# A change to a kernel

A Trainium2 kernel in Tile for eight cores. Each change is traced through the code before it is run; then its result is given, and at the end why.

## The inputs

From the reference program:

~~~python
D_MODEL = 1024
BATCH = 1
SEQ = 512
DEPTH = 2
N_A_LAYERS = DEPTH // 2
N_B_LAYERS = DEPTH - N_A_LAYERS
EPS = 1e-6
GLA_HEADS = 4
GLA_DK = D_MODEL // 2
GLA_DV = D_MODEL
GLA_HK = GLA_DK // GLA_HEADS
GLA_HV = GLA_DV // GLA_HEADS
GLA_GATE_RANK = 16
GLA_GATE_NORM = 16.0
GLA_CHUNK = 64
GLA_IN = 2 * GLA_DK + 2 * GLA_DV + GLA_GATE_RANK
FOX_HD = 64
FOX_HEADS = D_MODEL // FOX_HD
FOX_QBLOCK = 128
FOX_FGATE_BIAS = 2.0
PEER_HEADS = 8
PEER_NKEYS = 128
PEER_EXPERTS = PEER_NKEYS * PEER_NKEYS
PEER_TOPK = 16
PEER_DQ = 256
PEER_TOKBLOCK = 128
kernel_name = "yoco_gla_fox_peer_adaln"
F32 = jnp.float32
_drawn_inputs = setup_float32
def setup_float32(seed: int = 0) -> dict:
    key = jax.random.key(0)
    ks = jax.random.split(key, 21)
    def nrm(k, shape, scale):
        return jax.random.normal(k, shape, F32) * scale
    NA, NB, D = N_A_LAYERS, N_B_LAYERS, D_MODEL
    return {
        'x': nrm(ks[0], (BATCH, SEQ, D), 1.0),
        'c': nrm(ks[1], (BATCH, D), 1.0),
        'mod_w': nrm(ks[2], (DEPTH, D, 6 * D), 0.5 * D ** -0.5),
        'mod_b': nrm(ks[3], (DEPTH, 6 * D), 0.02),
        'gla_w_in': nrm(ks[4], (NA, D, GLA_IN), D ** -0.5),
        'gla_w_gate2': nrm(ks[5], (NA, GLA_GATE_RANK, GLA_DK), GLA_GATE_RANK ** -0.5),
        'gla_b_gate': nrm(ks[6], (NA, GLA_DK), 0.02),
        'gla_o_norm': 1.0 + nrm(ks[7], (NA, GLA_HV), 0.02),
        'gla_w_out': nrm(ks[8], (NA, GLA_DV, D), GLA_DV ** -0.5),
        'kv_mod_w': nrm(ks[9], (D, 2 * D), 0.5 * D ** -0.5),
        'kv_mod_b': nrm(ks[10], (2 * D,), 0.02),
        'fox_w_kvf': nrm(ks[11], (D, 2 * D + FOX_HEADS), D ** -0.5),
        'fox_b_f': FOX_FGATE_BIAS + nrm(ks[12], (FOX_HEADS,), 0.1),
        'fox_k_norm': 1.0 + nrm(ks[13], (FOX_HD,), 0.02),
        'fox_w_qg': nrm(ks[14], (NB, D, 2 * D), D ** -0.5),
        'fox_q_norm': 1.0 + nrm(ks[15], (NB, FOX_HD), 0.02),
        'fox_w_out': nrm(ks[16], (NB, D, D), D ** -0.5),
        'peer_w_q': nrm(ks[17], (DEPTH, D, PEER_HEADS * PEER_DQ), D ** -0.5),
        'peer_sub_keys': nrm(ks[18], (DEPTH, PEER_HEADS, 2, PEER_NKEYS, PEER_DQ // 2), (PEER_DQ // 2) ** -0.5),
        'peer_u': nrm(ks[19], (DEPTH, PEER_EXPERTS, D), D ** -0.5),
        'peer_v': nrm(ks[20], (DEPTH, PEER_EXPERTS, D), PEER_HEADS ** -0.5),
    }
def setup_float32(seed=0):
    import zlib
    import numpy as np
    out = dict(_drawn_inputs(seed))
    spreads = {}
    factors = {'gla_b_gate': 4.718,
     'gla_o_norm': 3.425,
     'kv_mod_b': 5.52,
     'fox_b_f': 49.448,
     'fox_k_norm': 8.0,
     'fox_q_norm': 8.0}
    for name, (base, spread) in spreads.items():
        noise = np.random.default_rng([zlib.crc32(name.encode()), seed]).standard_normal(out[name].shape)
        drawn = base * np.exp(spread * noise) if base else spread * noise
        out[name] = jnp.asarray(drawn.astype(out[name].dtype))
    for name, factor in factors.items():
        out[name] = (out[name] * factor).astype(out[name].dtype)
    return out
def setup_inputs():
    return {k: jnp.asarray(v).astype(jnp.bfloat16) for k, v in setup_float32(0).items()}
~~~

## The kernel

This version passes the check below. Parts that the changes do not touch are left out, as marked.

~~~python
from concourse import mybir
import concourse.bass as bass
import concourse.tile as tile
from concourse.kernels.custom_comms.mesh import (
    tile_mesh_alltoall_device,
    tile_mesh_allgather_device,
    tile_mesh_einops_device,
)
GROUPS = [list(range(8))]
BF = mybir.dt.bfloat16
F32 = mybir.dt.float32
I32 = mybir.dt.int32
A = mybir.AluOpType
AF = mybir.ActivationFunctionType
AX = mybir.AxisListType
EPS = 1e-6
ALL8 = ("core_a", "core_b", "hbm")
TB = 16
NB = 64 // TB
LOGEXP = "natural_log_exp_and_others"
def input_shard_spec():
    return {
        "peer_u": (None, ALL8, None),
        "peer_v": (None, ALL8, None),
# ... lines 25 to 30 left out
    }
def kernel(tc, ins, outs):
    nc = tc.nc
    pid = nc.partition_id()
    V, S, PE, PL = nc.vector, nc.scalar, nc.tensor, nc.gpsimd
    def a2a(o, i, stream=None):
        tile_mesh_alltoall_device(tc, o, i, replica_groups=GROUPS, stream=stream)
    def ag(o, i, stream=None):
        tile_mesh_allgather_device(tc, o, i, "R p f -> S p R f", replica_groups=GROUPS, stream=stream)
    with (
        tc.sbuf_pool(name="c", bufs=1) as C,
        tc.sbuf_pool(name="w", bufs=1) as W,
        tc.sbuf_pool(name="s", bufs=10) as SP,
# ... lines 44 to 56 stand in the diff
        S.preload_act_table_set(LOGEXP)
        c8 = C.tile([8, 128], BF, name="c8")
# ... lines 59 to 93 stand in the diff
        PL.affine_select(out=ident[:], in_=ident[:], compare_op=A.not_equal, fill=1.0, base=0, pattern=[[-1, 128]], channel_multiplier=1)
        tri = C.tile([128, 128], F32, name="tri")
        PL.memset(tri[:], 1.0)
        PL.affine_select(out=tri[:], in_=tri[:], compare_op=A.is_ge, fill=0.0, base=0, pattern=[[1, 128]], channel_multiplier=-1)
        mneg = C.tile([128, 128], BF, name="mneg")
        PL.memset(mneg[:], 0.0)
        PL.affine_select(out=mneg[:], in_=mneg[:], compare_op=A.is_ge, fill=-1e30, base=0, pattern=[[-1, 128]], channel_multiplier=1)
        ones = C.tile([128, 128], BF, name="ones")
        V.memset(ones[:], 1.0)
        bones = C.tile([128, 128], BF, name="bones")
        V.memset(bones[:], 0.0)
        V.memset(bones[0:64, 0:64], 1.0)
        V.memset(bones[64:128, 64:128], 1.0)
        smask = C.tile([128, 4, 128], BF, name="smask")
        V.memset(smask[:], 1.0)
        V.memset(smask[:, :, 0:1], 0.0)
        epst = C.tile([128, 1], F32, name="epst")
        V.memset(epst[:], EPS)
        iot = C.tile([128, 128, TB], BF, name="iot")
        PL.iota(iot[:], pattern=[[1, 128], [0, TB]], base=0, channel_multiplier=0, allow_small_or_imprecise_dtypes=True)
# ... lines 114 to 123 stand in the diff
        t = tp("tp_c")
        PE.transpose(t[:, 0:8], c8[:], ident[0:8, 0:8])
        cT = C.tile([128, 8], BF, name="cT")
        V.tensor_copy(cT[:], t[:, 0:8])
        t = tp("tp_b")
        PE.transpose(t[:, 0:112], mb[:], ident[0:112, 0:112])
        mbT = C.tile([128, 112], F32, name="mbT")
        V.tensor_copy(mbT[:], t[:, 0:112])
        modv = C.tile([128, 112], F32, name="modv")
        msA = C.tile([128, 2], F32, name="msA")
        mrA = C.tile([128, 8, 2], F32, name="mrA")
        p = mm("mpA")
        for j in range(2):
            for k in range(8):
                PE.matmul(p[:, j:j + 1], mwA[:, k, j * 128:(j + 1) * 128], cT[:, k:k + 1], start=(k == 0), stop=(k == 7))
        V.tensor_copy(msA[:], p[:, 0:2])
        ag(mrA[:], msA[:])
        V.tensor_tensor(modv[:, 0:16], mrA[:].rearrange("p a b -> p (a b)"), mbT[:, 0:16], A.add)
# ... lines 142 to 156 stand in the diff
                    PE.transpose(t[:, kk * 512 + i * 128:kk * 512 + (i + 1) * 128], xs[i][:, k * 128:(k + 1) * 128], ident[:])
            for kk in range(2):
                k = k2 * 2 + kk
                if kk == 0:
                    V.tensor_scalar(hT[:, k, :], t[:, kk * 512:(kk + 1) * 512], modv[:, 8 + k:9 + k], modv[:, k:k + 1], A.mult, A.add)
                else:
                    S.activation(hT[:, k, :], t[:, kk * 512:(kk + 1) * 512], AF.Identity, scale=modv[:, 8 + k:9 + k], bias=modv[:, k:k + 1])
        def proj(name, w, c0, c1, rhs):
            p = mm(name)
            for k in range(8):
                PE.matmul(p[0:c1 - c0, :], w[:, k, c0:c1], rhs(k), start=(k == 0), stop=(k == 7))
            return p
        def proj_tok(name, w, c0, lhs):
            p = mm(name)
            for i in range(4):
                for k in range(8):
                    PE.matmul(p[:, i * 128:(i + 1) * 128], lhs(k, i), w[:, k, c0:c0 + 128], start=(k == 0), stop=(k == 7))
            return p
        rh = lambda k: hT[:, k, :]
        pglow = proj("pglow", gw, 512, 528, rh)
        glow = sc("glow", BF)[0:16]
        V.tensor_copy(glow, pglow[0:16, :])
# ... lines 179 to 184 stand in the diff
            S.activation(az, zb, AF.Abs)
            S.activation(az, az, AF.Exp, scale=-1.0)
            S.activation(az, az, AF.Ln, bias=1.0)
            V.scalar_tensor_tensor(az, zb, 0.0, az, A.min, A.subtract)
            return az
        gk = log_sigmoid(zb, "gk")
        bb = SP.tile([128, 512], F32, name="bb", tag="s")
        V.tensor_tensor_scan(bb[:], smask[:].rearrange("p a b -> p (a b)"), gk, 0.0, A.mult, A.add)
        bq = bb[:].rearrange("p (a b) -> p a b", b=32)
        bc = bb[:].rearrange("p (a b) -> p a b", b=128)
        pk = proj("pk", gw, 128, 256, rh)
        pq = proj("pq", gw, 0, 128, rh)
        I16 = 1.0 / 16
        CL = 640.0
        dq = sc("dq")
        V.tensor_tensor(dq.rearrange("p (a b) -> p a b", b=32), bq, bq[:, :, 15:16].to_broadcast([128, 16, 32]), A.subtract)
        V.tensor_scalar(dq, dq, CL, None, A.min)
        S.activation(dq, dq, AF.Exp, scale=I16)
        qe = sc("qe", BF)
        V.scalar_tensor_tensor(qe, pq[:], 128.0 ** -0.5, dq, A.mult, A.mult)
        eb = sc("eb")
        S.activation(eb, bb[:], AF.Exp, scale=I16)
        qb = sc("qb", BF)
        V.scalar_tensor_tensor(qb, pq[:], 128.0 ** -0.5, eb, A.mult, A.mult)
        dl = sc("dl")
        V.tensor_tensor(dl.rearrange("p (a b) -> p a b", b=128), bc, bc[:, :, 127:128].to_broadcast([128, 4, 128]), A.subtract)
        S.activation(dl, dl, AF.Exp, scale=-I16)
        kd = sc("kd", BF)
        V.tensor_tensor(kd, pk[:], dl, A.mult)
# ... lines 214 to 224 stand in the diff
        pk4 = pk[:].rearrange("p (a b) -> p a b", b=128)
        for i in range(4):
            n = 32 * (i + 1)
            V.tensor_tensor(kh[:, :, OFF[i]:OFF[i] + n], dk[:, :, OFF[i]:OFF[i] + n], pk4[:, :, 0:n], A.mult)
        pv = proj_tok("pv", gw, 256, lambda k, i: hT[:, k, i * 128:(i + 1) * 128])
        vs = sc("vs", BF)
        S.copy(vs, pv[:])
        t = tp("tp_kd")
        for c in range(4):
            PE.transpose(t[:, c * 128:(c + 1) * 128], kd[:, c * 128:(c + 1) * 128], ident[:])
        kdT = sc("kdT", BF)
        V.tensor_copy(kdT, t[:, 0:512])
        pu = mm("pu")
        for c in range(3):
            PE.matmul(pu[:, c * 128:(c + 1) * 128], kdT[:, c * 128:(c + 1) * 128], vs[:, c * 128:(c + 1) * 128], start=True, stop=True)
# ... lines 240 to 242 left out
        S.copy(sb[:, 0:128], pu[:, 0:128])
        for c in range(1, 3):
            o = slice(c * 128, (c + 1) * 128)
            V.scalar_tensor_tensor(st[:, o], st[:, (c - 1) * 128:c * 128], dec[:, c, :], pu[:, o], A.mult, A.add)
            V.tensor_copy(sb[:, o], st[:, o])
        pa = mm("pa")
        for c in range(4):
            for i in range(4):
                n = 32 * (i + 1)
                o = c * 128 + i * 32
                PE.matmul(pa[0:n, o:o + 32], kh[:, c, OFF[i]:OFF[i] + n], qe[:, o:o + 32], start=True, stop=True)
        at = sc("at", BF)
        V.memset(at, 0.0)
        at4 = at.rearrange("p (a b) -> p a b", b=128)
        pa4 = pa[:].rearrange("p (a b) -> p a b", b=128)
        for i in range(4):
            n = 32 * (i + 1)
            V.tensor_tensor(at4[0:n, :, i * 32:i * 32 + 32], pa4[0:n, :, i * 32:i * 32 + 32], tri[0:n, i * 32:i * 32 + 32].unsqueeze(1).to_broadcast([n, 4, 32]), A.mult)
        po = mm("po")
        for c in range(4):
            o = slice(c * 128, (c + 1) * 128)
            PE.matmul(po[:, o], vs[:, o], at[:, o], start=True, stop=(c == 0))
            if c:
                PE.matmul(po[:, o], sb[:, (c - 1) * 128:c * 128], qb[:, o], start=False, stop=True)
        pg = proj("pg", gw, 384, 512, rh)
        def sigmoid(src, name, bias=None):
            s_ = sc(name)
            if bias is None:
                V.tensor_scalar(s_, src, -80.0, None, A.max)
            else:
                V.tensor_scalar(s_, src, bias, -80.0, A.add, A.max)
            S.activation(s_, s_, AF.Exp, scale=-1.0)
            V.tensor_scalar(s_, s_, 1.0, None, A.add)
            V.reciprocal(s_, s_)
            return s_
        sg = sigmoid(pg[:], "sg")
        V.scalar_tensor_tensor(sg, pg[:], vecf[:, 1:2], sg, A.mult, A.mult)
        osq = sc("osq", BF)
# ... lines 281 to 301 stand in the diff
            V.tensor_tensor(modv[:, o:o + n].rearrange("p (a b) -> p a b", b=w_), mrB[:, :, a:a + w_], mbT[:, o:o + n].rearrange("p (a b) -> p a b", b=w_), A.add)
        for o in (32, 56, 80, 104):
# ... lines 304 to 309 stand in the diff
        xT = XR.tile([128, 8, 64], F32, name="xT", tag="x")
# ... lines 311 to 318 stand in the diff
            ldw(wq[:], ins["peer_w_q"][l])
            keys = W.tile([128, 2, 128], BF, name="keys", tag="keys")
            nc.sync.dma_start(out=keys[:], in_=ins["peer_sub_keys"][l, 0].rearrange("h n d -> n h d"))
            t = tp("tp_k")
            for h in range(2):
                PE.transpose(t[:, h * 128:(h + 1) * 128], keys[:, h, :], ident[:])
# ... lines 325 to 346 stand in the diff
                for r in range(8):
                    PE.matmul(p[:, k * 64:(k + 1) * 64], wo[:, r, k * 128:(k + 1) * 128], rhs(r), start=(r == 0), stop=(r == 7))
            xn = XR.tile([128, 8, 64], F32, name=name, tag="x")
            V.tensor_tensor(xn[:], p[:].rearrange("p (a b) -> p a b", b=64), mod(g_off), A.mult)
            V.tensor_tensor(xn[:], xn[:], xin[:], A.add)
            return xn
        def rms(xn, name):
            sq = sc("sq" + name, BF)
            S.activation(sq, xn[:].rearrange("p a b -> p (a b)"), AF.Square)
            p = mm("pr" + name)
            for k in range(8):
                PE.matmul(p[:, 0:64], ones[:], sq[:, k * 64:(k + 1) * 64], start=(k == 0), stop=(k == 7))
            r = D.tile([128, 64], F32, name="rstd", tag="rstd")
            S.activation(r[:], p[:, 0:64], AF.Ln, bias=epst[:], scale=1.0 / 1024)
            S.activation(r[:], r[:], AF.Exp, scale=-0.5)
# ... lines 362 to 369 stand in the diff
        S.activation(ghs[:], ghs[:], AF.Ln, bias=epst[:], scale=1.0 / 256)
        S.activation(ghs[:], ghs[:], AF.Exp, scale=-0.5)
        ogn = C.tile([128, 8, 64], BF, name="ogn")
        V.tensor_tensor(
            ogn[:].rearrange("p (h two) t -> p h two t", two=2),
# ... lines 375 to 381 stand in the diff
            V.tensor_tensor(h3, xin[:], rb, A.mult)
            V.tensor_tensor(h3, h3, mod(sc_o), A.mult)
            h2 = D.tile([128, 512], BF, name="h2", tag="h2")
            V.tensor_tensor(h2[:].rearrange("p (a b) -> p a b", b=64), h3, mod(sh_o), A.add)
            ha = W.tile([128, 8, 512], BF, name="ha", tag="hT")
            ag(ha[:], h2[:])
# ... lines 388 to 394 stand in the diff
                if s == 0:
                    S.copy(q, p[:])
# ... lines 397 to 402 stand in the diff
                for i in range(4):
                    PE.matmul(p[:, i * 128:(i + 1) * 128], qs[s][:, i * 128:(i + 1) * 128], kT[:, s, :], start=True, stop=True)
                sx = sc("sx")
                V.scalar_tensor_tensor(sx.bitcast(I32).rearrange("p (a b) -> p a b", b=128), p[:].bitcast(I32).rearrange("p (a b) -> p a b", b=128), -128, ioti[:].unsqueeze(1).to_broadcast([128, 4, 128]), A.bitwise_and, A.bitwise_or)
                sy = sc("sy")
                for i in range(4):
                    sl = slice(i * 128, (i + 1) * 128)
                    V.max(VC[s][:, 0, i, 0:8], sx[:, sl])
                    V.match_replace(sy[:, sl], VC[s][:, 0, i, 0:8], sx[:, sl], -3e38)
# ... lines 412 to 414 left out
                V.tensor_scalar(VC[s][:, 1].rearrange("p a b -> p (a b)"), ci[:], 128.0 if s == 0 else 1.0, None, A.mult)
# ... lines 416 to 420 left out
            for (a0, na, nb) in ((0, 1, 16), (1, 1, 8), (2, 2, 5), (4, 4, 3), (8, 8, 1)):
                o = cd[:, :, off:off + na * nb].rearrange("p g (a b) -> p g a b", b=nb)
                V.tensor_tensor(o, v0_[:, :, a0:a0 + na].unsqueeze(3).to_broadcast([128, 8, na, nb]),
                                v1_[:, :, 0:nb].unsqueeze(2).to_broadcast([128, 8, na, nb]), A.add)
# ... lines 425 to 438 left out
            V.tensor_tensor(td[:], tv[:], tv[:, :, 0:1].to_broadcast([128, 4, 16]), A.subtract)
            S.activation(td[:], td[:], AF.Exp)
# ... lines 441 to 444 left out
            V.tensor_copy(trip[:, :, 0:2, :].rearrange("p i c k -> p c i k"), ii[:])
            zs = C.tile([128, 4], F32, name="zs", tag="zs")
            V.tensor_reduce(zs[:], td[:], axis=AX.X, op=A.add)
            V.reciprocal(zs[:], zs[:])
            V.tensor_tensor(trip[:, :, 2, :], td[:], zs[:].unsqueeze(2).to_broadcast([128, 4, 16]), A.mult)
            t = tp("tp_r")
            for i in range(4):
                PE.transpose(t[0:48, i * 128:(i + 1) * 128], trip[:, i].rearrange("p c k -> p (c k)"), ident[:])
            tT = C.tile([48, 512], BF, name="tT", tag="tT")
# ... lines 454 to 459 stand in the diff
                Pm = Q.tile([128, 128, TB], BF, name="Pm", tag="q")
                Qm = Q.tile([128, 128, TB], BF, name="Qm", tag="q")
                def bc3(c):
                    return rt[:, c, bs].unsqueeze(1).to_broadcast([128, 128, TB])
                V.tensor_tensor(Pm[:], iot[:], bc3(0), A.is_equal)
                V.tensor_tensor(Pm[:], Pm[:], bc3(2), A.mult)
                V.tensor_tensor(Qm[:], iot[:], bc3(1), A.is_equal)
                Gs = Q.tile([128, 8, 16, TB], BF, name="Gs", tag="q")
                for q in range(TB // 4):
                    p = mm("pG")
                    for j in range(4):
                        tt = q * 4 + j
# ... lines 472 to 501 stand in the diff
                            PE.matmul(p[:, kk * 128:(kk + 1) * 128], v[:, il, k * 128:(k + 1) * 128], Wb[:, il, :], start=(il == 0), stop=(il == 15))
                    S.copy(ys[:, :, hf * 4:hf * 4 + 4, :].rearrange("p s k t -> p k s t"), p[:].rearrange("p (k s t) -> p k s t", k=4, s=8))
                yr = D.tile([128, 8, 8 * TB], BF, name="yr", tag="yr")
                a2a(yr[:], ys[:].rearrange("p s k t -> p s (k t)"), stream="y")
                yf = D.tile([128, 8, TB], F32, name="yf", tag="yf")
                V.tensor_reduce(yf[:], yr[:].rearrange("p r (k t) -> p k t r", t=TB), axis=AX.X, op=A.add)
# ... lines 508 to 544 stand in the diff
        V.tensor_scalar(zf, pf[0:2, :], fb2[:], None, A.add)
        lf = log_sigmoid(zf, "lf", 2)
        one2 = sc("one2")[0:2]
        V.memset(one2, 1.0)
        cum = sc("cum")[0:2]
        V.tensor_tensor_scan(cum, one2, lf, 0.0, A.mult, A.add)
        cparts = []
        for j in range(3):
# ... lines 553 to 556 left out
            cparts.append(cb)
        def qk(name, c0, c1, bias, gain):
            p = proj("p" + name, fs, c0, c1, rh2)
            f = sc("f" + name)
            V.tensor_scalar(f, p[:], bias, None, A.add)
            sq = sc("q" + name, BF)
            S.activation(sq, f, AF.Square)
            ps = mm("ps" + name)
            PE.matmul(ps[:], bones[:], sq, start=True, stop=True)
            r = sc("r" + name)
            S.activation(r, ps[:], AF.Ln, bias=epst[:], scale=1.0 / 64)
            S.activation(r, r, AF.Exp, scale=-0.5)
            o = sc("o" + name, BF)
            V.scalar_tensor_tensor(o, f, gain, r, A.mult, A.mult)
            return o
        kn = qk("kn", 0, 128, fb[:, 0:1], vecf[:, 2:3])
        qn = qk("qn", 258, 386, fb[:, 1:2], vecf[:, 3:4])
        pv = proj("pvf", fs, 128, 256, rh2)
        vT = sc("vT", BF)
        V.tensor_scalar(vT, pv[:], fb[:, 3:4], None, A.add)
        t = tp("tp_v")
        for i in range(4):
            PE.transpose(t[:, i * 128:(i + 1) * 128], vT[:, i * 128:(i + 1) * 128], ident[:])
        vf = sc("vf", BF)
        V.tensor_copy(vf, t[:, 0:512])
# ... lines 582 to 610 stand in the diff
        fm = D.tile([128, 8, 64], BF, name="fm", tag="h2")
# ... lines 612 to 629 stand in the diff
~~~

## The check

Each version is built for the chip and then run in the instruction-level simulator with its race detector on. The run must end, and the outputs must be finite and agree with the reference within bounds. A version can fail by a data race, a semaphore race, a deadlock, NaN or inf, wrong values, a read of memory that it has not written, or a refusal by the build. The simulator fills memory that was never written with NaN and refuses most reads of bytes that still belong to an earlier tile. Tile gives a tile its slot at its first write; tiles of one tag take their slots in the order in which the code first writes them, while other ready work may be reordered; a deadlock over slots is found when the kernel is built.

## Change 1, to the kernel above

~~~diff
--- before.py
+++ after.py
@@ -44,13 +44,24 @@
         tc.sbuf_pool(name="d", bufs=2) as D,
         tc.sbuf_pool(name="q", bufs=8) as Q,
         tc.sbuf_pool(name="r", bufs=3) as XR,
-        tc.psum_pool(name="mm", bufs=6) as PM,
-        tc.psum_pool(name="tp", bufs=2) as PT,
+        tc.psum_pool(name="mm", bufs=3) as PM,
+        tc.psum_pool(name="pa", bufs=2) as PA,
+        tc.psum_pool(name="tp", bufs=1) as PT,
+        tc.psum_pool(name="tu", bufs=2) as PU,
     ):
         def mm(name):
             return PM.tile([128, 512], F32, name=name, tag="mm")
+        def ma(name):
+            return PA.tile([128, 512], F32, name=name, tag="pa")
+        tph = PT.tile([128, 2, 512], BF, name="tph")
+        tpn = [0]
         def tp(name):
-            return PT.tile([128, 1024], BF, name=name, tag="tp")
+            tpn[0] ^= 1
+            return tph[:, tpn[0]]
+        def tu(name):
+            return PU.tile([128, 1024], BF, name=name, tag="tu")
+        def gate(dma, on):
+            tc.add_manual_dep(dma.ins, on.ins.name, mybir.DependencyInfo(mybir.DependencyClass.Sync, mybir.DependencyReason.DATA), reason="gate")
         def sc(name, dt=F32):
             t = SP.tile([128, 512], F32, name=name, tag="s")
             return t[:] if dt == F32 else t[:].bitcast(dt)[:, 0:512]
@@ -59,35 +70,42 @@
         nc.sync.dma_start(out=c8[:], in_=ins["c"][0].rearrange("(k p) -> k p", p=128))
         mwA = Q.tile([128, 8, 256], BF, name="mwA", tag="q")
         nc.sync.dma_start(out=mwA[:], in_=ins["mod_w"][0][:, bass.ds(pid * 256, 256)].rearrange("(k p) c -> p k c", p=128))
-        mb = C.tile([112, 128], BF, name="mb")
-        nc.sync.dma_start(out=mb[0:48, :], in_=ins["mod_b"][0].rearrange("(j p) -> j p", p=128))
-        nc.sync.dma_start(out=mb[48:96, :], in_=ins["mod_b"][1].rearrange("(j p) -> j p", p=128))
-        nc.sync.dma_start(out=mb[96:112, :], in_=ins["kv_mod_b"].rearrange("(j p) -> j p", p=128))
         xs = []
         for i in range(4):
             x = Q.tile([128, 1024], BF, name="x", tag="q")
             nc.sync.dma_start(out=x[:], in_=ins["x"][0, i * 128:(i + 1) * 128, :])
             xs.append(x)
+        mb = C.tile([112, 128], BF, name="mb")
+        nc.scalar.dma_start(out=mb[0:48, :], in_=ins["mod_b"][0].rearrange("(j p) -> j p", p=128))
+        nc.scalar.dma_start(out=mb[48:96, :], in_=ins["mod_b"][1].rearrange("(j p) -> j p", p=128))
+        nc.scalar.dma_start(out=mb[96:112, :], in_=ins["kv_mod_b"].rearrange("(j p) -> j p", p=128))
         wi = ins["gla_w_in"][0]
         gw = W.tile([128, 8, 528], BF, name="gw", tag="pw")
         def ldw(dst, src):
-            nc.sync.dma_start(out=dst, in_=src.rearrange("(k p) c -> p k c", p=128))
+            return nc.sync.dma_start(out=dst, in_=src.rearrange("(k p) c -> p k c", p=128))
         ldw(gw[:, :, 512:528], wi[:, 3072:3088])
         ldw(gw[:, :, 128:256], wi[:, bass.ds((pid // 2) * 128 + 512, 128)])
         ldw(gw[:, :, 0:128], wi[:, bass.ds((pid // 2) * 128, 128)])
-        ldw(gw[:, :, 256:384], wi[:, bass.ds(pid * 128 + 1024, 128)])
-        ldw(gw[:, :, 384:512], wi[:, bass.ds(pid * 128 + 2048, 128)])
         wg2 = C.tile([16, 128], BF, name="wg2")
         nc.sync.dma_start(out=wg2[:], in_=ins["gla_w_gate2"][0])
         vecs = C.tile([128, 4], BF, name="vecs")
         nc.sync.dma_start(out=vecs[:, 0:1], in_=ins["gla_b_gate"].rearrange("a p -> p a"))
         nc.sync.dma_start(out=vecs[:, 1:2], in_=ins["gla_o_norm"].rearrange("a p -> p a"))
+        ldw(gw[:, :, 256:384], wi[:, bass.ds(pid * 128 + 1024, 128)])
+        ldw(gw[:, :, 384:512], wi[:, bass.ds(pid * 128 + 2048, 128)])
+        mwB = []
+        for (l, o) in ((0, 2048), (0, 2304), (1, 0), (1, 256), (1, 512), (2, 0)):
+            w = Q.tile([128, 8, 256], BF, name="mwB", tag="q")
+            n = (512, 768, 256)[l]
+            src = ins["kv_mod_w"] if l == 2 else ins["mod_w"][l]
+            ldw(w[:], src[:, bass.ds(pid * n + o, 256)])
+            mwB.append(w)
         for h in range(2):
             nc.sync.dma_start(out=vecs[h * 64:h * 64 + 64, 2:3], in_=ins["fox_k_norm"].rearrange("(p a) -> p a", a=1))
             nc.sync.dma_start(out=vecs[h * 64:h * 64 + 64, 3:4], in_=ins["fox_q_norm"].rearrange("a p -> p a"))
         bf2 = C.tile([2, 1], BF, name="bf2")
         nc.sync.dma_start(out=bf2[:], in_=ins["fox_b_f"].rearrange("(p a) -> p a", a=1))
-        xo = Q.tile([64, 1024], BF, name="xo", tag="q")
+        xo = XR.tile([64, 1024], BF, name="xo", tag="x")
         nc.sync.dma_start(out=xo[:], in_=ins["x"][0, bass.ds(pid * 64, 64), :])
         ident = C.tile([128, 128], BF, name="ident")
         PL.memset(ident[:], 0.0)
@@ -114,10 +132,6 @@
         ioti = C.tile([128, 128], I32, name="ioti")
         PL.iota(ioti[:], pattern=[[1, 128]], base=0, channel_multiplier=0)
         vecf = C.tile([128, 4], F32, name="vecf")
-        V.tensor_copy(vecf[:], vecs[:])
-        V.tensor_scalar(vecf[:, 3:4], vecf[:, 3:4], 0.125, None, A.mult)
-        bff = C.tile([2, 1], F32, name="bff")
-        V.tensor_copy(bff[:], bf2[:])
         sel = C.tile([2, 2, 128], BF, name="sel")
         for h in range(2):
             V.tensor_scalar(sel[:, h, :], ident[0:2, h:h + 1].to_broadcast([2, 128]), -1.0, None, A.mult)
@@ -142,15 +156,18 @@
         V.tensor_scalar(modv[:, 8:16], modv[:, 8:16], 1.0, None, A.add)
         ssq = C.tile([128, 4], F32, name="ssq")
         for i in range(4):
-            junk = Q.tile([128, 1024], BF, name="junk", tag="q")
-            S.activation(junk[:], xs[i][:], AF.Square, accum_out=ssq[:, i:i + 1])
+            junk = SP.tile([128, 512], F32, name="junk", tag="s")[:].bitcast(BF)
+            if i % 2 == 0:
+                S.activation(junk, xs[i][:], AF.Square, accum_out=ssq[:, i:i + 1])
+            else:
+                V.scalar_tensor_tensor(junk, xs[i][:], 1.0, xs[i][:], A.mult, A.mult, accum_out=ssq[:, i:i + 1])
         S.activation(ssq[:], ssq[:], AF.Ln, bias=epst[:], scale=1.0 / 1024)
         S.activation(ssq[:], ssq[:], AF.Exp, scale=-0.5)
         for i in range(4):
             V.tensor_scalar(xs[i][:], xs[i][:], ssq[:, i:i + 1], None, A.mult)
         hT = W.tile([128, 8, 512], BF, name="hT", tag="hT")
         for k2 in range(4):
-            t = tp("tp_h")
+            t = tu("tp_h")
             for kk in range(2):
                 k = k2 * 2 + kk
                 for i in range(4):
@@ -179,6 +196,7 @@
         pz = mm("pz")
         PE.matmul(pz[:], wg2[:], glow, start=True, stop=True)
         zb = sc("zb")
+        V.tensor_copy(vecf[:, 0:2], vecs[:, 0:2])
         V.tensor_scalar(zb, pz[:], vecf[:, 0:1], None, A.add)
         def log_sigmoid(zb, name, np_=128):
             az = sc(name + "a")[0:np_]
@@ -214,11 +232,12 @@
         dec = C.tile([128, 4, 1], F32, name="dec")
         S.activation(dec[:], bc[:, :, 127:128], AF.Exp, scale=I16)
         OFF = [0, 32, 96, 192]
-        dk = W.tile([128, 4, 320], F32, name="dk", tag="Ag")
+        scr = W.tile([128, 8192], F32, name="scr", tag="v")
+        dk = scr[:, 0:1280].rearrange("p (a b) -> p a b", b=320)
         for i in range(4):
             n = 32 * (i + 1)
             V.tensor_tensor(dk[:, :, OFF[i]:OFF[i] + n], bc[:, :, 0:n], bc[:, :, 32 * i + 15:32 * i + 16].to_broadcast([128, 4, n]), A.subtract)
-        dkf = dk[:].rearrange("p a b -> p (a b)")
+        dkf = scr[:, 0:1280]
         V.tensor_scalar(dkf, dkf, -CL, None, A.max)
         S.activation(dkf, dkf, AF.Exp, scale=-I16)
         kh = W.tile([128, 4, 320], BF, name="kh")
@@ -281,21 +300,17 @@
         S.activation(osq, po[:], AF.Square)
         pss = mm("pss")
         PE.matmul(pss[:], ones[:], osq, start=True, stop=True)
-        gm = Q.tile([128, 8, 96], F32, name="gm", tag="q")
+        gm = scr[:, 1280:2048].rearrange("p (a b) -> p a b", b=96)
         V.tensor_tensor(gm[:, :, 0:32].bitcast(BF), po[:].rearrange("p (s t) -> p s t", t=64), sg.rearrange("p (s t) -> p s t", t=64), A.mult)
         S.copy(gm[:, :, 32:96], pss[:].rearrange("p (s t) -> p s t", t=64))
-        gr = Q.tile([128, 8, 96], F32, name="gr", tag="q")
-        a2a(gr[:], gm[:])
-        mwB = W.tile([128, 8, 1536], BF, name="mwB", tag="v")
-        ldw(mwB[:, :, 0:512], ins["mod_w"][0][:, bass.ds(pid * 512 + 2048, 512)])
-        ldw(mwB[:, :, 512:1280], ins["mod_w"][1][:, bass.ds(pid * 768, 768)])
-        ldw(mwB[:, :, 1280:1536], ins["kv_mod_w"][:, bass.ds(pid * 256, 256)])
+        gr = scr[:, 2048:2816].rearrange("p (a b) -> p a b", b=96)
+        a2a(gr, gm)
         msB = C.tile([128, 12], F32, name="msB")
         mrB = C.tile([128, 8, 12], F32, name="mrB")
-        p = mm("mpB")
+        p = ma("mpB")
         for j in range(12):
             for k in range(8):
-                PE.matmul(p[:, j:j + 1], mwB[:, k, j * 128:(j + 1) * 128], cT[:, k:k + 1], start=(k == 0), stop=(k == 7))
+                PE.matmul(p[:, j:j + 1], mwB[j // 2][:, k, j % 2 * 128:j % 2 * 128 + 128], cT[:, k:k + 1], start=(k == 0), stop=(k == 7))
         V.tensor_copy(msB[:], p[:, 0:12])
         ag(mrB[:], msB[:], stream="mods")
         for (o, n, a, w_) in ((16, 32, 0, 4), (48, 48, 4, 6), (96, 16, 10, 2)):
@@ -304,6 +319,10 @@
             V.tensor_scalar(modv[:, o:o + 8], modv[:, o:o + 8], 1.0, None, A.add)
         def mod(o):
             return modv[:, o:o + 8].unsqueeze(2).to_broadcast([128, 8, 64])
+        V.tensor_copy(vecf[:, 2:4], vecs[:, 2:4])
+        V.tensor_scalar(vecf[:, 3:4], vecf[:, 3:4], 0.125, None, A.mult)
+        bff = C.tile([2, 1], F32, name="bff")
+        V.tensor_copy(bff[:], bf2[:])
         t = tp("tp_x")
         for k in range(8):
             PE.transpose(t[:, k * 64:(k + 1) * 64], xo[:, k * 128:(k + 1) * 128], ident[0:64, 0:64])
@@ -311,8 +330,8 @@
         V.tensor_copy(xT[:], t[:, 0:512].rearrange("p (a b) -> p a b", b=64))
         def load_wo(src):
             w = W.tile([128, 8, 1024], BF, name="wo", tag="Ag")
-            for i in range(2):
-                nc.sync.dma_start(out=w[:, 4 * i:4 * i + 4, :], in_=src[512 * i:512 * (i + 1)].rearrange("(k p) c -> p k c", p=128))
+            for i in range(4):
+                nc.sync.dma_start(out=w[:, 2 * i:2 * i + 2, :], in_=src[256 * i:256 * (i + 1)].rearrange("(k p) c -> p k c", p=128))
             return w
         def load_route(l):
             wq = W.tile([128, 8, 256], BF, name="wq", tag="wq")
@@ -325,22 +344,32 @@
             kT = W.tile([128, 2, 128], BF, name="keysT", tag="keysT")
             V.tensor_copy(kT[:], t[:, 0:256].rearrange("p (a b) -> p a b", b=128))
             return wq, kT
-        def load_u(l):
-            uT = W.tile([128, 16, 8, 128], BF, name="uT", tag="uT")
+        def load_us(l):
+            res = []
             for q in range(8):
                 us = Q.tile([128, 2, 1024], BF, name="us", tag="q")
                 nc.sync.dma_start(out=us[:], in_=ins["peer_u"][l, q * 256:(q + 1) * 256].rearrange("(k p) d -> p k d", p=128))
+                res.append(us)
+            return res
+        def new_uT():
+            return W.tile([128, 16, 8, 128], BF, name="uT", tag="uT")
+        def trans_u(uT, uss, qs_):
+            for q in qs_:
                 for j in range(2):
-                    t = tp("tp_u")
+                    t = tu("tp_u")
                     for k in range(8):
-                        PE.transpose(t[:, k * 128:(k + 1) * 128], us[:, j, k * 128:(k + 1) * 128], ident[:])
-                    V.tensor_copy(uT[:, q * 2 + j].rearrange("p a b -> p (a b)"), t[:])
-            return uT
-        def load_v(l):
+                        PE.transpose(t[:, k * 128:(k + 1) * 128], uss[q][:, j, k * 128:(k + 1) * 128], ident[:])
+                    dst = uT[:, q * 2 + j].rearrange("p a b -> p (a b)")
+                    if j == 0:
+                        V.tensor_copy(dst, t[:])
+                    else:
+                        S.copy(dst, t[:])
+        def load_v(l, gates):
             v = W.tile([128, 16, 1024], BF, name="v", tag="v")
-            for q in range(4):
-                nc.sync.dma_start(out=v[:, q * 4:(q + 1) * 4, :], in_=ins["peer_v"][l, q * 512:(q + 1) * 512].rearrange("(k p) d -> p k d", p=128))
-            return v
+            def step(q):
+                d = nc.sync.dma_start(out=v[:, q * 2:(q + 1) * 2, :], in_=ins["peer_v"][l, q * 256:(q + 1) * 256].rearrange("(k p) d -> p k d", p=128))
+                return d
+            return v, step
         def out_proj(wo, rhs, g_off, xin, name):
             p = mm("p_" + name)
             for k in range(8):
@@ -362,8 +391,9 @@
             return r[:].unsqueeze(1).to_broadcast([128, 8, 64])
         wo0 = load_wo(ins["gla_w_out"][0])
         rt0 = load_route(0)
-        uT0 = load_u(0)
-        v0 = load_v(0)
+        us0 = load_us(0)
+        uT0 = new_uT()
+        trans_u(uT0, us0, range(8))
         grs = gr[:, :, 32:96].rearrange("p (h two) t -> p h two t", two=2)
         ghs = C.tile([128, 4, 64], F32, name="ghs")
         V.tensor_tensor(ghs[:], grs[:, :, 0, :], grs[:, :, 1, :], A.add)
@@ -375,7 +405,7 @@
             gr[:, :, 0:32].bitcast(BF).rearrange("p (h two) t -> p h two t", two=2),
             ghs[:].unsqueeze(2).to_broadcast([128, 4, 2, 64]), A.mult)
         x1 = out_proj(wo0, lambda r: ogn[:, r, :], 16, xT, "x1")
-        def peer(l, xin, wq, kT, uT, v, sh_o, sc_o, g_o, name):
+        def peer(l, xin, wq, kT, uT, vl, sh_o, sc_o, g_o, name, after_u, blk):
             rb = rms(xin, name)
             h2f = sc("h2f" + name)
             h3 = h2f.rearrange("p (a b) -> p a b", b=64)
@@ -388,7 +418,7 @@
             hk = ha[:].rearrange("p r (k t) -> p k r t", t=64)
             qs = []
             for s in range(2):
-                p = mm("pqr")
+                p = ma("pqr")
                 for k in range(8):
                     PE.matmul(p[:], wq[:, k, s * 128:(s + 1) * 128], hk[:, k], start=(k == 0), stop=(k == 7))
                 q = sc("qr", BF)
@@ -397,6 +427,16 @@
                 else:
                     V.tensor_copy(q, p[:])
                 qs.append(q)
+            Ag = W.tile([128, 16, 512], BF, name="Ag", tag="Ag")
+            v, vstep = vl
+            def u_phase():
+                for il in range(16):
+                    p = ma("pA")
+                    for k in range(8):
+                        PE.matmul(p[:], uT[:, il, k, :], hk[:, k], start=(k == 0), stop=(k == 7))
+                    g_ = S.activation(Ag[:, il, :], p[:], AF.Gelu)
+                    if vstep and il % 2 == 0:
+                        gate(vstep(il // 2), g_)
             VC = [C.tile([128, 2, 4, 16], F32, name=f"VC{s}", tag=f"VC{s}") for s in range(2)]
             for s in range(2):
                 p = mm("psr")
@@ -454,6 +494,9 @@
             V.tensor_copy(tT[:], t[0:48, 0:512])
             rt = D.tile([128, 3, 64], BF, name="rt", tag="rt")
             tile_mesh_einops_device(tc, rt[:], tT[:], rearrange="R (c k) (S t) -> S (R k) c t", sizes=dict(c=3, t=64), replica_groups=GROUPS)
+            u_phase()
+            S.preload_act_table_set(LOGEXP)
+            after_u()
             Gr = []
             for b in range(NB):
                 bs = slice(b * TB, (b + 1) * TB)
@@ -472,30 +515,22 @@
                         PE.matmul(p[:, j * 128:(j + 1) * 128], Qm[:, :, tt], Pm[:, :, tt], start=True, stop=True)
                     src = p[:].rearrange("p (t s i) -> p t s i", t=4, s=8)
                     dst = Gs[:, :, :, q * 4:q * 4 + 4].rearrange("p s i t -> p t s i")
-                    if q % 2:
-                        S.copy(dst, src)
-                    else:
-                        V.tensor_copy(dst, src)
+                    S.copy(dst, src)
                 g = D.tile([128, 8, 16 * TB], BF, name="Gr", tag="Gr")
                 a2a(g[:], Gs[:].rearrange("p s i t -> p s (i t)"), stream="g")
                 Gr.append(g)
-            Ag = W.tile([128, 16, 512], BF, name="Ag", tag="Ag")
-            for il in range(16):
-                p = mm("pA")
-                for k in range(8):
-                    PE.matmul(p[:], uT[:, il, k, :], hk[:, k], start=(k == 0), stop=(k == 7))
-                S.activation(Ag[:, il, :], p[:], AF.Gelu)
-            S.preload_act_table_set(LOGEXP)
             xn = XR.tile([128, 8, 64], F32, name="x_" + name, tag="x")
             for b in range(NB):
                 Wb = Q.tile([128, 16, 8 * TB], BF, name="Wb", tag="q")
-                V.tensor_tensor(
-                    Wb[:].rearrange("p i (r t) -> p i r t", t=TB),
-                    Gr[b][:].rearrange("p r (i t) -> p i r t", t=TB),
-                    Ag[:].rearrange("p i (r b t) -> p i b r t", r=8, t=TB)[:, :, b], A.mult)
+                for i4 in range(4):
+                    il4 = slice(i4 * 4, i4 * 4 + 4)
+                    V.tensor_tensor(
+                        Wb[:, il4].rearrange("p i (r t) -> p i r t", t=TB),
+                        Gr[b][:].rearrange("p r (i t) -> p i r t", t=TB)[:, il4],
+                        Ag[:].rearrange("p i (r b t) -> p i b r t", r=8, t=TB)[:, il4, b], A.mult)
                 ys = D.tile([128, 8, 8, TB], BF, name="ys", tag="ys")
                 for hf in range(2):
-                    p = mm("pY")
+                    p = ma("pY")
                     for kk in range(4):
                         k = hf * 4 + kk
                         for il in range(16):
@@ -508,37 +543,56 @@
                 bs = slice(b * TB, (b + 1) * TB)
                 V.tensor_tensor(yf[:], yf[:], mod(g_o)[:, :, 0:TB], A.mult)
                 V.tensor_tensor(xn[:, :, bs], yf[:], xin[:, :, bs], A.add)
+                blk(b, xn)
             return xn
-        x2 = peer(0, x1, rt0[0], rt0[1], uT0, v0, 24, 32, 40, "p0")
+        kvf = ins["fox_w_kvf"]
         fw = W.tile([128, 8, 514], BF, name="fw", tag="pw")
-        kvf = ins["fox_w_kvf"]
-        ldw(fw[:, :, 0:128], kvf[:, bass.ds(pid * 128, 128)])
-        ldw(fw[:, :, 128:256], kvf[:, bass.ds(pid * 128 + 1024, 128)])
-        ldw(fw[:, :, 256:258], kvf[:, bass.ds(pid * 2 + 2048, 2)])
-        ldw(fw[:, :, 258:386], ins["fox_w_qg"][0][:, bass.ds(pid * 128, 128)])
-        ldw(fw[:, :, 386:514], ins["fox_w_qg"][0][:, bass.ds(pid * 128 + 1024, 128)])
-        wo1 = load_wo(ins["fox_w_out"][0])
+        fb = C.tile([128, 4], F32, name="fb")
+        fb2 = C.tile([2, 1], F32, name="fb2")
         shv = C.tile([128, 2, 8], BF, name="shv")
-        V.tensor_copy(shv[:, 0, :], modv[:, 96:104])
-        V.tensor_copy(shv[:, 1, :], modv[:, 48:56])
-        p = mm("pfb")
-        for (c0, c1, o, m) in ((0, 128, 0, 0), (258, 386, 1, 1), (386, 514, 2, 1), (128, 256, 3, 0), (256, 258, 4, 0)):
-            for k in range(8):
-                PE.matmul(p[0:c1 - c0, o:o + 1], fw[:, k, c0:c1], shv[:, m, k:k + 1], start=(k == 0), stop=(k == 7))
+        hold = {}
+        def fox_weights():
+            ldw(fw[:, :, 0:128], kvf[:, bass.ds(pid * 128, 128)])
+            ldw(fw[:, :, 128:256], kvf[:, bass.ds(pid * 128 + 1024, 128)])
+            ldw(fw[:, :, 256:258], kvf[:, bass.ds(pid * 2 + 2048, 2)])
+            ldw(fw[:, :, 258:386], ins["fox_w_qg"][0][:, bass.ds(pid * 128, 128)])
+            ldw(fw[:, :, 386:514], ins["fox_w_qg"][0][:, bass.ds(pid * 128 + 1024, 128)])
+            V.tensor_copy(shv[:, 0, :], modv[:, 96:104])
+            V.tensor_copy(shv[:, 1, :], modv[:, 48:56])
+            p = mm("pfb")
+            for (c0, c1, o, m) in ((0, 128, 0, 0), (258, 386, 1, 1), (386, 514, 2, 1), (128, 256, 3, 0), (256, 258, 4, 0)):
+                for k in range(8):
+                    PE.matmul(p[0:c1 - c0, o:o + 1], fw[:, k, c0:c1], shv[:, m, k:k + 1], start=(k == 0), stop=(k == 7))
+            for k in range(8):
+                PL.tensor_scalar(fw[:, k, 0:258], fw[:, k, 0:258], modv[:, 104 + k:105 + k], None, A.mult)
+                PL.tensor_scalar(fw[:, k, 258:514], fw[:, k, 258:514], modv[:, 56 + k:57 + k], None, A.mult)
+            V.tensor_copy(fb[:], p[:, 0:4])
+            V.tensor_tensor(fb2[:], p[0:2, 4:5], bff[:], A.add)
+        xa = {}
+        def fox_blk(b, xc):
+            if b == 0:
+                xa["t"] = W.tile([128, 4, 8, 128], BF, name="xa", tag="hT")
+            if b == NB - 1:
+                hold["us1"] = load_us(1)
+                hold["wo1"] = load_wo(ins["fox_w_out"][0])
+                hold["rt1"] = load_route(1)
+            bs = slice(b * TB, (b + 1) * TB)
+            sq = D.tile([128, 8, TB], BF, name="sqb", tag="sqb")
+            S.activation(sq[:], xc[:, :, bs], AF.Square)
+            p = mm("prb")
+            for k in range(8):
+                PE.matmul(p[:, 0:TB], ones[:], sq[:, k, :], start=(k == 0), stop=(k == 7))
+            r = D.tile([128, TB], F32, name="rstdb", tag="rstdb")
+            S.activation(r[:], p[:, 0:TB], AF.Ln, bias=epst[:], scale=1.0 / 1024)
+            S.activation(r[:], r[:], AF.Exp, scale=-0.5)
+            xn = D.tile([128, 8, TB], BF, name="xnb", tag="xnb")
+            V.tensor_tensor(xn[:], xc[:, :, bs], r[:].unsqueeze(1).to_broadcast([128, 8, TB]), A.mult)
+            ag(xa["t"][:].rearrange("p b r f -> p r b f")[:, :, b], xn[:].rearrange("p k t -> p (k t)"), stream="x")
+        x2 = peer(0, x1, rt0[0], rt0[1], uT0, load_v(0, True), 24, 32, 40, "p0", fox_weights, fox_blk)
+        wo1 = hold["wo1"]
+        rt1 = hold["rt1"]
         fs = fw
-        for k in range(8):
-            V.tensor_scalar(fs[:, k, 0:258], fw[:, k, 0:258], modv[:, 104 + k:105 + k], None, A.mult)
-            V.tensor_scalar(fs[:, k, 258:514], fw[:, k, 258:514], modv[:, 56 + k:57 + k], None, A.mult)
-        fb = C.tile([128, 4], F32, name="fb")
-        V.tensor_copy(fb[:], p[:, 0:4])
-        fb2 = C.tile([2, 1], F32, name="fb2")
-        V.tensor_tensor(fb2[:], p[0:2, 4:5], bff[:], A.add)
-        rb = rms(x2, "f")
-        xn = D.tile([128, 512], BF, name="xn", tag="h2")
-        V.tensor_tensor(xn[:].rearrange("p (a b) -> p a b", b=64), x2[:], rb, A.mult)
-        xa = W.tile([128, 8, 512], BF, name="xa", tag="hT")
-        ag(xa[:], xn[:])
-        xk = xa[:].rearrange("p r (k t) -> p k r t", t=64)
+        xk = xa["t"][:].rearrange("p b r (k t) -> p k r b t", t=TB)
         rh2 = lambda k: xk[:, k]
         pf = proj("pf", fs, 256, 258, rh2)
         zf = sc("zf")[0:2]
@@ -582,29 +636,33 @@
         pgf = proj("pgf", fs, 386, 514, rh2)
         sgf = sigmoid(pgf[:], "sgf", fb[:, 2:3])
         osb = sc("osb", BF)
-        for i in range(4):
+        smx = C.tile([128, 8], F32, name="smx")
+        ssm = C.tile([128, 8], F32, name="ssm")
+        pof = PA.tile([128, 8, 64], F32, name="pof", tag="pa")
+        n_ = 0
+        for i in (3, 2, 1, 0):
             n = (i + 1) * 128
-            pof = mm("pof")
             for h in range(2):
+                j8 = i * 2 + h
                 hs = slice(h * 64, (h + 1) * 64)
                 p = mm("psc")
+                n_ += 1
                 PE.matmul(p[:, 0:n], qn[hs, i * 128:n], kn[hs, 0:n], start=True, stop=False)
                 for j in range(3):
                     PE.matmul(p[:, 0:n], sel[:, h, :], cparts[j][:, 0:n], start=False, stop=False)
                 PE.matmul(p[:, i * 128:n], ident[:], mneg[:], start=False, stop=True)
-                st2 = D.tile([128, 2], F32, name="st2", tag="st2")
-                V.tensor_reduce(st2[:, 0:1], p[:, 0:n], axis=AX.X, op=A.max, negate=True)
+                V.tensor_reduce(smx[:, j8:j8 + 1], p[:, 0:n], axis=AX.X, op=A.max, negate=True)
                 pe = sc("pe", BF)
-                S.activation(pe[:, 0:n], p[:, 0:n], AF.Exp, bias=st2[:, 0:1], accum_out=st2[:, 1:2])
+                S.activation(pe[:, 0:n], p[:, 0:n], AF.Exp, bias=smx[:, j8:j8 + 1], accum_out=ssm[:, j8:j8 + 1])
                 t = tp("tp_p")
                 for j in range(i + 1):
                     PE.transpose(t[:, j * 128:(j + 1) * 128], pe[:, j * 128:(j + 1) * 128], ident[:])
                 pT = sc("pT", BF)
                 V.tensor_copy(pT[:, 0:n], t[:, 0:n])
                 for j in range(i + 1):
-                    PE.matmul(pof[:, h * 64:(h + 1) * 64], pT[:, j * 128:(j + 1) * 128], vf[:, j * 128 + h * 64:j * 128 + h * 64 + 64], start=(j == 0), stop=(j == i))
-                V.reciprocal(st2[:, 1:2], st2[:, 1:2])
-                V.tensor_scalar(osb[:, i * 128 + h * 64:i * 128 + h * 64 + 64], pof[:, h * 64:(h + 1) * 64], st2[:, 1:2], None, A.mult)
+                    PE.matmul(pof[:, j8, :], pT[:, j * 128:(j + 1) * 128], vf[:, j * 128 + h * 64:j * 128 + h * 64 + 64], start=(j == 0), stop=(j == i))
+        V.reciprocal(ssm[:], ssm[:])
+        V.tensor_tensor(osb.rearrange("p (a b) -> p a b", b=64), pof[:], ssm[:].unsqueeze(2).to_broadcast([128, 8, 64]), A.mult)
         t = tp("tp_o")
         for i in range(4):
             PE.transpose(t[:, i * 128:(i + 1) * 128], osb[:, i * 128:(i + 1) * 128], ident[:])
@@ -612,18 +670,25 @@
         V.tensor_tensor(fm[:].rearrange("p a b -> p (a b)"), t[:, 0:512], sgf, A.mult)
         fr = C.tile([128, 8, 64], BF, name="fr")
         a2a(fr[:], fm[:])
-        rt1 = load_route(1)
-        uT1 = load_u(1)
-        v1 = load_v(1)
+        uT1 = new_uT()
+        trans_u(uT1, hold["us1"], range(8))
+        v1 = load_v(1, True)
+        for q in range(8):
+            v1[1](q)
         x3 = out_proj(wo1, lambda r: fr[:, r, :], 64, x2, "x3")
-        x4 = peer(1, x3, rt1[0], rt1[1], uT1, v1, 72, 80, 88, "p1")
-        xb = D.tile([128, 512], BF, name="xb", tag="h2")
-        V.tensor_copy(xb[:], x4[:].rearrange("p a b -> p (a b)"))
-        t = tp("tp_f")
-        for k in range(8):
-            PE.transpose(t[0:64, k * 128:(k + 1) * 128], xb[:, k * 64:(k + 1) * 64], ident[:])
-        xw = Q.tile([64, 1024], BF, name="xw", tag="q")
-        V.tensor_copy(xw[:], t[0:64, :])
-        xf = W.tile([64, 8, 1024], BF, name="xf", tag="Ag")
-        ag(xf[:], xw[:])
-        nc.sync.dma_start(out=outs[0][0].rearrange("(r t) d -> t r d", t=64), in_=xf[:])
+        of = {}
+        def out_blk(b, xc):
+            bs = slice(b * TB, (b + 1) * TB)
+            xb = D.tile([128, 8, TB], BF, name="xb", tag="xnb")
+            V.tensor_copy(xb[:], xc[:, :, bs])
+            t = tu("tp_f")
+            for k in range(8):
+                PE.transpose(t[0:TB, k * 128:(k + 1) * 128], xb[:, k, :], ident[:])
+            xw = Q.tile([TB, 1024], BF, name="xw", tag="q")
+            S.copy(xw[:], t[0:TB, :])
+            if b == 0:
+                of["t"] = W.tile([TB, 2, 8, 1024], BF, name="xf", tag="uT")
+            xfb = of["t"][:, b % 2]
+            ag(xfb, xw[:], stream="x")
+            nc.sync.dma_start(out=outs[0][0].rearrange("(r b t) d -> t b r d", r=8, t=TB)[:, b], in_=xfb)
+        peer(1, x3, rt1[0], rt1[1], uT1, (v1[0], None), 72, 80, 88, "p1", lambda: None, out_blk)
~~~

### Trace

1. The hunks, in order.
- Pools: mm 6→3, new pa (2), tp 2→1 as one `tph` with two halves, new tu (2); helpers `ma`, `tu`, `gate`.
- Loads: `mb` moves to the scalar queue; `mwB` becomes six `q` tiles; `xo` moves to tag `x`.
- `vecf` is filled later and in parts, `bff` later. `junk` moves to tag `s`, two squares move to VectorE.
- `dk`, `gm`, `gr` become slices of `scr`, tag `v`.
- `load_wo` uses four DMAs. `load_u` splits into `load_us`, `new_uT`, `trans_u`. `load_v` returns a stepper.
- `peer`: `u_phase` moves before the G loop, with gates and callbacks `after_u` and `blk`; `Wb` is written in quarters; `pqr`, `pA`, `pY` go to `pa`.
- Fox: weights load in `fox_weights` and are scaled on GpSimd; x is gathered per block into `xa`; the attention loop descends and shares one `pof`.
- Output: transposed, gathered and stored per block.

2. PSUM space. `tph` is 2·512·2 = 2048 bytes, one bank. `tu` tiles are 1024·2 = 2048 bytes. `pof` is 8·64·4 = 2048 bytes. The pools take 3+2+1+2 = 8 banks, which the Trainium skill's PSUM page gives as the total. It fits exactly.

3. Do any users of `tp` exceed 512 columns? `tp_b` takes 112, `tp_x`, `tp_r`, `tp_kd`, `tp_p` and `tp_o` at most 512, and `tp_k` 256. The 1024-wide ones (`tp_h`, `tp_u`, `tp_f`) all moved to `tu`. PE may write one half while VectorE reads the other, in one bank; both halves belong to one tile, and Tile serializes two engines in one bank of a tensor. Closed.

4. mm with three slots. First writes in the gated part run mpA, pglow, pz, pk, pq, pv, pu, pa, po, pg, pss. pv needs pz's slot, which `zb` frees. pu needs one of pk, pq, pv: pk ends at `kh`, which needs only `bb`. po can overlap pu, which does not wait for po; pa is read before po is first written. pg takes the next slot. Last trio: po, pg and pss, of which po and pss live until `gm`; `sg` needs only pg, and pss needs only `osq` from po. No cycle. Later, `pfb` is read by `fb` and `fb2`, then the pG tiles rotate.

5. Tag `q`, eight slots: mwA, x0..x3, mwB0..2 fill them. mwB3, mwB4 and mwB5 take slots as they come free, such as mwA's, x0's or x1's. Does the release of x0 need mwB? It needs the hT transposes, whose `tu` eviction needs `modv` from mwA only. Then us0 takes freed slots as mpB finishes. us1 takes all eight after Wb3; between that and `trans_u(uT1, ...)` no printed line writes a `q` tile. Closed.

6. mwB indices: pieces 0 and 1 are columns pid·512+2048 and +2304 (j 0..3), pieces 2..4 are pid·768+0, 256, 512 (j 4..9), piece 5 is kv (j 10, 11). `mwB[j // 2]` with `j % 2 * 128` gives j=0 → piece 0 column 0; j=5 → piece 2 column 128; j=11 → piece 5 column 128. This matches `(16, 32, 0, 4), (48, 48, 4, 6), (96, 16, 10, 2)`.

7. `vecf`: columns 0:2 are copied before `vecf[:, 0:1]` in `zb` and `vecf[:, 1:2]` in `sg`. Columns 2:4 are copied before `qk`. `bff` precedes `fox_weights`. All are written before they are read.

8. `junk` is 512 F32 words seen as 1024 BF, and each input has 1024 columns. The VectorE form gives x·1.0·x with an fp32 `accum_out`. Both inputs start at partition 0. Is the accumulated value a plain sum? The printed lines do not state the reduction. A sum is what the argument on a multiply-multiply form is useful for; this stays a small doubt.

9. `scr`: dk 0:1280 = 4·320, gm 1280:2048 = 8·96, gr 2048:2816 = 8·96. They are disjoint, within 8192 words = 32768 bytes, the same as `v`. `a2a(gr, gm)` reads one range and receives into another. The next tile of the tag, v0, is first written in `u_phase`, after `ogn` has read `gr`; the slot release covers that.

10. Other `W` tags. `Ag`: wo0, Ag of layer 0, wo1 (loaded in block 3 after Wb3's reads are traced), Ag of layer 1. `hT`: hT, ha, xa, ha. `uT`: uT0, uT1, xf; xf is 2·8·1024·2 = 32768 bytes, and uT holds 16·8·128·2 = 32768. `x`: xo, xT, x1, then x2 reuses xo's slot, x3 xT's, x4 x1's, each dead by then. New `D` tags sqb, rstdb and xnb add about 1.2 KiB; the total cannot be formed with lines left out.

11. `gate(vstep(il // 2), g_)`: il = 0, 2, …, 14 gives steps 0..7, each two rows of v, so all 16 are written. Each DMA is traced after its Gelu, and no Gelu needs v. No cycle. In layer 1 `vstep` is None and all eight steps are issued beforehand. `Wb` in quarters covers i 0..15, with operands [128,4,8,16].

12. Could `blk` close a cycle? `Gr` has two slots and four tiles, so g2 waits for Wb0's read and g3 for Wb1's. In layer 1 the `q` order is …, Gs3, Wb0, xw0, Wb1. So Wb1 follows xw0, which follows the y exchange of block 0. g3 thus follows y0. y0 needs Wb0, v and Ag, and Wb0 needs g0. Live then: Gs2, Gs3, Wb0, xw0, inside eight slots. It would lock only if y0 had to wait for g3; they carry different streams, "y" and "g". How the mesh helper orders streams is not printed, so this is the main remaining risk. In layer 0 `fox_blk` writes no `q` tile before block 3.

13. `xa` is [128,4,8,128]. The gather destination for b is [128,8,128] and the input is [128,128]. `xk` is "p k r b t", so column r·64+b·16+t is the token order; `xk[:, k]` has 8·4·16 = 512 columns. All four blocks are written before `pf`.

14. `fox_weights`: pfb matmuls read `fw` before the in-place scaling, which is SBUF-only on GpSimd with [128,1] scalars, and legal there. The `fb` copies read PSUM on VectorE. `modv` 56.. and 104.. already carry +1.

15. `pof`: eight groups in one bank, each with `start=(j == 0)`. The Trainium skill's PSUM page says such a start clears the bits of the whole bank but not its data. At i=3 h=0 four matmuls finish, then j8=7 starts; the finished columns keep their sums. Interleaving would break it, but two TensorE writes of one tile keep queue order, and each group's matmuls are traced consecutively. The last group is j8=1 with one matmul. All of pof, smx and ssm is written before `V.reciprocal`. Column j8·64 equals i·128+h·64. `pof` is the only PSUM input of the final multiply.

16. Live `s` tiles in that loop: kn, qn, vf, sgf, plus pe and pT are six; osb is first written after the loop. Ten slots are enough.

17. Output: xb [128,16] per k transposes to t[0:16, k·128..]; xw is [16,1024]; xfb is [16,8,1024]. Row r·64+b·16+t matches "(r b t) d -> t b r d". b=2 reuses half 0 after the b=0 store has read it, a tracked access, and the peers' ready handshake follows it as it does for rotating `yr`.

18. No fault is found on the printed lines. The riskiest new access is the per-block `xw` in tag `q` between Wb tiles while `Gr` has two slots; the line that closes it is `a2a(yr[:], ..., stream="y")`, which needs nothing from the later "g" exchanges. The second is `pof`, closed by sequential groups. A lock among the exchanges or a refusal over hidden helper rules is the leftover. The forecast is that the version passes.

Verdict before the run: it passes the check (chance of passing: 70 in 100).

### Result

The version deadlocked.

~~~text
concourse.bass_interp.DeadlockException: Deadlock detected!
Tile Gr_3065 (needed by I-3067, InstRemoteDMABroadcastHostgenTriggerAnt from custom_comms/mesh.py::135) is waiting for a slot of tag 'Gr' (without tag= or offset=, a tile's tag is its name) of pool 'd' (bufs=2); all of that tag's slots are held by Gr_2991, Gr_3028.
If the tiles on a line above must be live at the same time, raise bufs= for their tag or give some of them another tag.
Core 0, ins I-3070, InstRemoteDMABroadcastHostgenTriggerAnt from custom_comms/mesh.py::144 deadlocked waiting for instruction I-3067, InstRemoteDMABroadcastHostgenTriggerAnt from custom_comms/mesh.py::135 to complete in instruction I-3070
Core 0, ins I-3071, InstRemoteWaitInc from custom_comms/mesh.py::156 deadlocked waiting for instruction I-3070, InstRemoteDMABroadcastHostgenTriggerAnt from custom_comms/mesh.py::144 to complete in instruction I-3071
Core 0, ins I-3071, InstRemoteWaitInc from custom_comms/mesh.py::156 deadlocked waiting for instruction I-3067, InstRemoteDMABroadcastHostgenTriggerAnt from custom_comms/mesh.py::135 to start in instruction I-3071
Core 0, ins I-3213, InstRemoteDMABroadcastHostgenTriggerAnt from custom_comms/mesh.py::135 deadlocked waiting for instruction I-3071, InstRemoteWaitInc from custom_comms/mesh.py::156 to start in instruction I-3213
Core 0, ins I-3216, InstRemoteDMABroadcastHostgenTriggerAnt from custom_comms/mesh.py::144 deadlocked waiting for instruction I-3213, InstRemoteDMABroadcastHostgenTriggerAnt from custom_comms/mesh.py::135 to complete in instruction I-3216
Core 0, ins I-3217, InstRemoteWaitInc from custom_comms/mesh.py::156 deadlocked waiting for instruction I-3216, InstRemoteDMABroadcastHostgenTriggerAnt from custom_comms/mesh.py::144 to complete in instruction I-3217
Core 0, ins I-3217, InstRemoteWaitInc from custom_comms/mesh.py::156 deadlocked waiting for instruction I-3213, InstRemoteDMABroadcastHostgenTriggerAnt from custom_comms/mesh.py::135 to start in instruction I-3217
[cut]
~~~

## Trying a fix

Steps 12 and 18 left this chain open on one condition, and the message meets it. Counting numbers along the code, Gr_3065 is layer 1's fourth `Gr`; Gr_2991 and Gr_3028 are blocks 1 and 2. I-3067, I-3070 and I-3071 are its exchange, and I-3213 is block 0's "y" exchange, which waits for I-3071 to start despite its other stream. The fourth `Gr` needs `Wb` of block 1 to read Gr_2991. That `Wb` is first written after `xw` of block 0, also tag `q`, and `xw` needs I-3213's result: a cycle. The change set it off by putting `xw` between `Wb` tiles. A repair can free `Wb` from that order. Moving `xw` suffices; layer 0's callback writes no `q` tile before block 3. The message is cut.

~~~diff
--- before.py
+++ after.py
@@ -685,5 +685,5 @@
             for k in range(8):
                 PE.transpose(t[0:TB, k * 128:(k + 1) * 128], xb[:, k, :], ident[:])
-            xw = Q.tile([TB, 1024], BF, name="xw", tag="q")
+            xw = SP.tile([TB, 1024], BF, name="xw", tag="s")
             S.copy(xw[:], t[0:TB, :])
             if b == 0:
~~~

With `xw` in tag `s`, block 1's `Wb` follows only `Wb` of block 0 in tag order, so it reads its `Gr`, the fourth exchange starts and the y exchange follows. `xw` takes 1024·2 = 2048 bytes, exactly an `s` slot, so no space is added; four such tiles meet ten slots whose routing tiles are dead by then. The output exchange and everything behind the old deadlock remain untested, which is the main risk. Chance of passing: 77 in 100.

The patched version passed the check.

The run confirms that moving `xw` alone cures the fault: the program had no completable order, and now it has one. It adds no ordering between exchanges and gives up no part of the change. A tag of its own in pool `d` would also do, for 2·2048 bytes if the space is there. That the routing's `s` tiles are dead rests partly on left-out lines. The patched version was not run on a chip.

## Why change 1 failed

The check's rule decides the case: tiles of one tag are first written in the order in which the code writes them, so a free slot among the eight of tag `q` does not let `Wb` of block 1 pass `xw` of block 0. Before the change the single `xw` came after every `Wb`, so the same two `Gr` slots and the same two streams closed no cycle.

On a chip. The build stops while the instructions are being ordered, so no program exists and nothing reaches a chip.

The trace in hindsight. Step 12 stopped short after tracing nearly the whole cycle: "g3 thus follows y0" is right. It also names the condition for a lock, that y0 has to wait for g3, but leaves it as a risk because "they carry different streams, "y" and "g"". Step 18 then closed that risk with the false statement that the y exchange "needs nothing from the later "g" exchanges". Code order was visible: all four `a2a(g[:], ...)` calls precede the first `a2a(yr[:], ...)`.

Step 15 rests on this argument: two TensorE writes of one tile keep queue order, and each group's matmuls are traced consecutively. The patched version passed with `pof` as it stands, so no fault showed there.

To carry over. When a per-block callback adds a tile to a tag that the block loop also uses, list that tag's first-write order and check whether the new tile depends, directly or through another exchange, on an exchange that waits for the loop's next tile. Do not take differing `stream=` names as proof that exchanges are independent.
